# A change to a kernel

A Trainium2 kernel in Tile. Each change is traced through the code before it is run; then its result is given, and at the end why.

## The inputs

From the reference program:

~~~python
D_MODEL = 1024
BATCH = 1
SEQ = 1024
DEPTH = 2
GRID_W = 64
CTX_LEN = 256
N_EVEN = (DEPTH + 1) // 2
N_ODD = DEPTH // 2
NORM_EPS = 1e-6
A_HEADS = 12
A_KV_HEADS = 4
A_HEAD_DIM = 64
A_GROUP = A_HEADS // A_KV_HEADS
A_Q_W = A_HEADS * A_HEAD_DIM
A_KV_W = A_KV_HEADS * A_HEAD_DIM
ROPE_THETA = 10000.0
Q_BLOCK = 128
B_DIM = 512
B_CONV_WIDTH = 31
EVEN_IN = A_Q_W + 2 * A_KV_W + 2 * B_DIM
EVEN_MIX = A_Q_W + B_DIM
C_DIM = 512
C_ORDER = 2
C_SHORT = 3
C_EMB = 33
C_FILTER_HIDDEN = 64
C_FAST_DECAY = 0.3
C_SLOW_DECAY = 1.5
C_DECAY_TARGET = 1e-2
C_IN = (C_ORDER + 1) * C_DIM
D_HEADS = 4
D_KEY_DIM = 128
D_VAL_DIM = 128
D_FORGET = D_HEADS * D_KEY_DIM
D_DIM = D_HEADS * D_VAL_DIM
D_CHUNK = 32
D_IN = 3 * D_FORGET + 2 * D_DIM
ODD_IN = C_IN + D_IN
ODD_MIX = C_DIM + D_DIM
D_FF = 2816
FFN_CONV_WIDTH = 3
kernel_name = 'hybrid_dit_gqa_conformer_hyena_hgrn2'
~~~

The reference program's inputs, by name, type and shape:

~~~text
x: float32 [1, 1024, 1024]
c: float32 [1, 1024]
ctx: float32 [1, 256, 1024]
c_ctx: float32 [1024]
ada_w: float32 [2, 1024, 6144]
ada_b: float32 [2, 6144]
norm1_g: float32 [2, 1024]
norm2_g: float32 [2, 1024]
final_g: float32 [1024]
ev_w_in: float32 [1, 1024, 2304]
ev_q_gain: float32 [1, 64]
ev_k_gain: float32 [1, 64]
ev_conv_w: float32 [1, 31, 512]
ev_conv_b: float32 [1, 512]
ev_ln_g: float32 [1, 512]
ev_ln_b: float32 [1, 512]
ev_w_out: float32 [1, 1280, 1024]
od_w_in: float32 [1, 1024, 4096]
od_short_w: float32 [1, 3, 1536]
od_short_b: float32 [1, 1536]
od_filt_w1: float32 [1, 33, 64]
od_filt_b1: float32 [1, 64]
od_filt_w2: float32 [1, 64, 64]
od_filt_b2: float32 [1, 64]
od_filt_w3: float32 [1, 64, 2048]
od_filt_freq: float32 [1, 64]
od_hyena_skip: float32 [1, 2, 512]
od_lower_bound: float32 [2, 2, 512]
od_gnorm_g: float32 [1, 128]
od_w_out: float32 [1, 1024, 1024]
ffn_w_up: float32 [2, 1024, 5632]
ffn_conv_w: float32 [2, 3, 5632]
ffn_conv_b: float32 [2, 5632]
ffn_w_down: float32 [2, 2816, 1024]
~~~

## The kernel

This version passes the check below. Parts that the changes do not touch are left out, as marked.

~~~python
import math
from contextlib import ExitStack, contextmanager
import numpy as np
import concourse.bass as bass
import concourse.tile as tile
from concourse import mybir
from concourse.masks import make_identity
F32 = mybir.dt.float32
F32R = mybir.dt.float32r
AF = mybir.ActivationFunctionType
ALU = mybir.AluOpType
AX = mybir.AxisListType
PSUM = bass.MemoryType.PSUM
P = 128
D = 1024
KD = D // P
TC = 256
TL = 1024
T = TC + TL
# ... lines 20 to 25 left out
GAP = 15
UL = TC + GAP + TL
# ... lines 28 to 31 left out
        self.parts, self.at, self.n = [], {}, 0
    def add(self, name, a):
        a = np.asarray(a)
        assert a.shape[0] == P
        a = a.reshape(P, -1)
        self.at[name] = (self.n, a.shape[1])
        self.parts.append(a)
        self.n += a.shape[1]
# ... lines 40 to 55 left out
def constants():
# ... lines 57 to 105 left out
    st = np.zeros(T + 8, f32)
    st[0::32] = 1.0
    a["reset"] = np.ascontiguousarray(np.broadcast_to(st, (P, T + 8)))
    return a
def layout(i):
# ... lines 111 to 113 left out
    a["adaw"] = np.ascontiguousarray(
# ... lines 115 to 178 left out
class Side:
    def __init__(self):
        self.gens, self.owed = [], 0.0
    def add(self, g):
        self.gens.append(g)
    def run(self, us):
        self.owed += us
        while self.gens and self.owed > 0:
            try:
                self.owed -= next(self.gens[0])
            except StopIteration:
                self.gens.pop(0)
        if not self.gens:
            self.owed = 0.0
    def drain(self):
        self.run(1e9)
# ... lines 195 to 201 left out
class Kern:
    def __init__(self, tc, ctx, ins, at):
        self.tc, self.nc, self.ctx, self.i, self.at = tc, tc.nc, ctx, ins, at
        self.dbg = {}
    def pool(self, name, bufs=1, space=None, stack=None, side=None):
# ... lines 207 to 214 left out
    def setup(self):
# ... lines 216 to 221 left out
        self.st = self.pool("st", bufs=2)
# ... lines 223 to 240 left out
    def psum(self, name, nL, nb, ns=0):
# ... lines 242 to 245 left out
        if ns:
            self.s_ps()
# ... lines 248 to 250 left out
    def b_ps(self, name="bp", dt=F32):
        return self.ps.tile([P, 512], dt, name=name, tag="b", bufs=self.nb)
    def s_ps(self, name="sp"):
        return self.ps.tile([P, 512], F32, name=name, tag="s", bufs=self.ns)
    def a_ps(self, name="ap"):
        return self.ps.tile([P, 512], F32, name=name, tag="a", bufs=1)
    @contextmanager
    def later(self, n):
        p = self.tc.cur_priority
        self.tc.cur_priority = p + n
        yield
        self.tc.cur_priority = p
    def wunit(self, src, cols=1024):
        nc = self.nc
        raw = self.wp.tile([P, self.wu], F32, name="wraw", tag="wraw", bufs=self.nraw)
        hi = self.wp.tile([P, self.wu], F32R, name="whi", tag="whi", bufs=self.nw)
        lo = self.wp.tile([P, self.wu], F32R, name="wlo", tag="wlo", bufs=self.nw)
        nc.sync.dma_start(out=raw[:, :cols], in_=src)
        nc.scalar.copy(hi[:, :cols], raw[:, :cols])
        nc.gpsimd.tensor_tensor(out=lo[:, :cols], in0=raw[:, :cols], in1=hi[:, :cols].bitcast(F32),
                                op=ALU.subtract)
        return hi, lo
    def mm3(self, out, lh, ll, rh, rl, first, last):
        mm = self.nc.tensor.matmul
        mm(out, lhsT=lh, rhs=rh, start=first, stop=False)
        mm(out, lhsT=lh, rhs=rl, start=False, stop=False)
        mm(out, lhsT=ll, rhs=rh, start=False, stop=last)
    def silu_c(self):
        nc = self.nc
        self.sc = self.cst.tile([P, KD, 32], F32, name="sc")
        nc.vector.memset(self.sc, 0.0)
        nc.scalar.activation(self.sc[:, :, 0:2], self.col("cT", KD, 2), AF.Silu)
    def ada_set(self, l, s, buf, psf, N=1024, js=(0, 1, 2, 3)):
        for _ in self.ada_gen(l, s, buf, psf, N, js):
            pass
    def ada_gen(self, l, s, buf, psf, N, js=(0, 1, 2, 3)):
        nc = self.nc
        ps = psf("adaps")
        for k in range(KD):
            for a in range(0, 2048, N):
                if a // 512 not in js:
                    continue
                w = buf()[:, :N]
                nc.sync.dma_start(out=w, in_=self.i["adaw"][l, s, k, a // 1024][:, a % 1024:a % 1024 + N])
                for b in range(0, N, 512):
                    i = js.index((a + b) // 512)
                    nc.tensor.matmul(ps[32 * i:32 * i + 32, :], lhsT=self.sc[:, k, :],
                                     rhs=w[:, b:b + 512], start=(k == 0), stop=(k == KD - 1),
                                     tile_position=(0, 32 * i))
            yield 1.0
        R = 32 * len(js)
        sb = self.st.tile([P, 512], F32, name="adasb", tag="row", bufs=1)
        nc.scalar.copy(sb[:R], ps[:R])
        pt = psf("adapt")
        for b in range(4):
            nc.tensor.transpose(pt[:, b * R:(b + 1) * R], sb[:R, b * P:(b + 1) * P], self.ident[:R, :R])
        src = pt[:, :4 * R].rearrange("p (b j c) -> p j b c", b=4, c=32)[:, :, :, 0:2]
        bias = self.col(f"adab{l}", 48, 2)[:, s * 16:(s + 1) * 16, :].rearrange("p (j b) c -> p j b c", j=4)
# ... lines 309 to 318 stand in the diff
                nc.sync.dma_start(out=w, in_=self.i["adaw"][l, s, k, j // 2][:, j % 2 * 512:j % 2 * 512 + 512])
                for i, c in enumerate(cs):
                    f = self.sc[:, k, c:c + 1]
                    if k == 0 or pool:
                        t = pool() if k else a[i]
                        (nc.gpsimd if pool else nc.vector).tensor_scalar(out=t, in0=w, scalar1=f, scalar2=None, op0=ALU.mult)
                        if k:
                            self.add(a[i], a[i], t, pool=True)
                    else:
                        self.stt(a[i], w, f, a[i])
                yield 0.7 * len(cs)
            ps = psf("adv")
            n = len(cs)
            for b in range(4):
                for i in range(n):
                    nc.tensor.matmul(ps[:, b * n + i:b * n + i + 1], lhsT=a[i][:, b * P:(b + 1) * P],
                                     rhs=self.ones[:, 0:1], start=True, stop=True)
            m = slice(s * 16 + 4 * j, s * 16 + 4 * j + 4)
            self.add(self.modT[l][:, m, cs[0]:cs[-1] + 1], ps[:, :4 * n].rearrange("p (b c) -> p b c", c=n),
                     bias[:, m, cs[0]:cs[-1] + 1])
    def ada_A(self, l, j, ks=slice(0, KD), cs=(0, 1)):
        nc = self.nc
        m = self.modT[l][:, (1 + 3 * j) * KD:(2 + 3 * j) * KD, :]
        g = self.col(f"n{j + 1}g{l}")
        for c in cs:
            nc.vector.scalar_tensor_tensor(out=self.A[l][j][:, ks, c], in0=m[:, ks, c], scalar=1.0, in1=g[:, ks],
                                           op0=ALU.add, op1=ALU.mult)
    def mod(self, l, j, k, c):
        return self.modT[l][:, j * KD + k, c:c + 1]
    def rsqrt(self, ms, n):
        r = self.st.tile([P, n], F32, name="rs_r", bufs=10)
        self.nc.gpsimd.tensor_tensor(out=r, in0=ms, in1=self.mhalf[:, :n], op=ALU.pow)
        return r
    def ss_add(self, acc, x, k, N, scratch=None, last=False):
        sq = acc
        if k:
            sq = (scratch("sq") if scratch else self.st.tile([P, 512], F32, name="sq", tag="sq", bufs=3))[:, :N]
        self.nc.scalar.activation(sq, x, AF.Square)
        if k and not last:
            self.add(acc, acc, sq, pool=True)
        return sq
    def ss_finish(self, parts, N, count, psf=None, pb=None):
        nc = self.nc
        psf = psf or self.b_ps
        n = N // P
        sums = psf("sums")
        for j in range(n):
            for i, p in enumerate(parts):
                nc.tensor.matmul(sums[:, j:j + 1], lhsT=p[:, j * P:(j + 1) * P], rhs=self.ones[:, 0:1],
                                 start=(i == 0), stop=(i == len(parts) - 1))
        ms = self.st.tile([P, 4], F32, name="ms")
        nc.vector.tensor_scalar(out=ms[:, :n], in0=sums[:, :n], scalar1=1.0 / count, scalar2=EPS,
                                op0=ALU.mult, op1=ALU.add)
        r = self.rsqrt(ms[:, :n], n)
        pb = psf("rsb") if pb is None else pb
        for j in range(n):
            nc.tensor.transpose(pb[:, j * P:(j + 1) * P], r[:, j:j + 1].to_broadcast([P, P]), self.ident)
        return pb
    def rs_rows(self, chunks, N, count, psf=None, pb=None, scratch=None):
        acc = (scratch("acc") if scratch else self.st.tile([P, 512], F32, name="sq", tag="sq", bufs=3))[:, :N]
        for k, x in enumerate(chunks):
            sq = self.ss_add(acc, x, k, N, scratch, k == len(chunks) - 1)
        return self.ss_finish((acc, sq), N, count, psf, pb)
    TT = ((0, TC, 0), (TC, 512, 1), (TC + 512, 512, 1))
    TTL = ((0, 512, 1), (512, 512, 1))
    def norm_h(self, l, j, x, hh, hl, tts, pbs, fp=None, ks=range(KD)):
        nc = self.nc
        for (o, N, lat), pb in zip(tts, pbs):
            cc = 1 - lat
            for k in ks:
                if not fp:
                    t = self.st.tile([P, 512], F32, name="nt", tag="sq", bufs=3)[:, :N]
                else:
                    if k % 2 == 0:
                        tt = fp.tile([P, hh[0].shape[1]], F32, name="nt", tag="fc", bufs=2)
                    t = tt[:, k % 2 * 512:k % 2 * 512 + N]
                h, lo = hh[k][:, o:o + N], hl[k][:, o:o + N]
                nc.vector.scalar_tensor_tensor(out=t, in0=x[k][:, o:o + N], scalar=self.A[l][j][:, k, cc:cc + 1],
                                               in1=pb[:, :N], op0=ALU.mult, op1=ALU.mult)
                b = self.mod(l, 3 * j, k, cc)
                if k % 2:
                    nc.scalar.activation(t, t, AF.Identity, bias=b)
                    nc.scalar.copy(h, t)
                    self.add(lo, t, h.bitcast(F32), ALU.subtract, pool=True)
                else:
# ... lines 404 to 410 stand in the diff
        tiles = list(enumerate(tts))
        cuts = (0,) + tuple(c % len(tts) for c in cuts) + (len(tts),)
        for group in (tiles[a:b] for a, b in zip(cuts, cuts[1:])):
            ss = [accs(n)[:, :t[1][1]] for n, t in enumerate(group)]
            for m in range(KD):
                wk = weights(m)
                if len(group) == 1 and self.ns and m % 2:
                    ps = self.b_ps("pj")
                elif group[0][1][1] < 512 and len(group) == 1:
                    ps = self.s_ps("pj")
                else:
                    ps = self.lat_ps("pj")
                for n, (i, (o, N, lat)) in enumerate(group):
                    out = ps[:, 512 * n:512 * n + N]
                    for k in range(K):
                        lh, ll = wk(k)
                        self.mm3(out, lh, ll, hs[k][0][:, o:o + N], hs[k][1][:, o:o + N], k == 0, k == K - 1)
# ... lines 428 to 433 stand in the diff
                    pb = self.s_ps("rsb")
                pb = self.ss_finish((ss[n], sq[n]), N, D, pb=pb)
                if not self.ns:
                    r = self.wp.tile([P, 512], F32, name="rsr", tag="rsr", bufs=2)
                    self.nc.scalar.copy(r[:, :N], pb[:, :N])
                    pb = r
                pbs.append(pb)
        return pbs
    def split(self, hi, lo, src, dve=False):
        (self.nc.vector.tensor_copy if dve else self.nc.scalar.copy)(hi, src)
        self.nc.vector.tensor_tensor(out=lo, in0=src, in1=hi.bitcast(F32), op=ALU.subtract)
    def dense(self, wk, h, which=(0, 1)):
        lo = h[0][0].shape[1] - TL
        pc = self.b_ps("dc") if 0 in which else None
        pl = self.lat_ps("dl") if 1 in which else None
        K = len(h)
        if pc is not None:
            for k in range(K):
                lh, ll = wk(k)
                self.mm3(pc[:, :TC], lh, ll, h[k][0][:, :TC], h[k][1][:, :TC], k == 0, k == K - 1)
        if pl is not None:
            for n in range(2):
                o = lo + 512 * n
                for k in range(K):
                    lh, ll = wk(k)
                    self.mm3(pl[:, 512 * n:512 * n + 512], lh, ll, h[k][0][:, o:o + 512],
                             h[k][1][:, o:o + 512], k == 0, k == K - 1)
        return pc, pl
    def layer0(self):
        nc = self.nc
        self.nw, self.nraw, self.nb, self.nL = 3, 2, 2, 2
        keep = ExitStack()
        with ExitStack() as sa:
            hpool = self.pool("hA", stack=sa)
            ha = [[hpool.tile([P, TC + 512], F32R, name=f"h{m}{k}") for k in range(KD)] for m in "hl"]
            self.wp = self.pool("wpA", stack=sa)
            with ExitStack() as sx:
                xp = self.pool("xA", stack=sx, side="right")
                with ExitStack() as s0:
                    tp = self.pool("tA", stack=s0)
                    x = [xp.tile([P, T], F32, name=f"x{k}") for k in range(KD)]
                    def half(n):
                        self.ada_set(0, 0, lambda: tp.tile([P, 512], F32, name="adaw", tag="adaw", bufs=26), self.b_ps,
                                     512, (n, 2 + n))
                        self.ada_A(0, 0, slice(4 * n, 4 * n + 4))
                    acc = sq = tp.tile([P, T], F32, name="acc")
                    for k in range(KD):
                        nc.sync.dma_start(out=x[k], in_=self.i["xT"][k])
                        if k:
                            sq = tp.tile([P, T], F32, name="sq", tag="sq", bufs=2)
                        nc.scalar.activation(sq, x[k], AF.Square)
                        if k:
                            self.add(acc, acc, sq)
                    lat = self.lat_ps("rsl")
                    pbs = [None, lat[:, :512], lat[:, 512:]]
                    pbs = [self.ss_finish([acc[:, o:o + N]], N, D, pb=pb)
                           for pb, (o, N, _) in zip(pbs, self.TT)]
                    half(0)
                    ready = [self.glu(0, 1), self.glu(0, 0)]
                    half(1)
                hpool = self.pool("hB", stack=sa)
                adp = self.pool("adA", stack=sa)
                self.qkg, self.rgc, self.rgs = (adp.tile([P] + sh, F32, name=n) for n, sh in
                                                (("qkg", [2, 32, 2]), ("rgc", [8, 2, 32, 2]), ("rgs", [8, 2, 32, 2])))
                hb = [[hpool.tile([P, 512], F32R, name=f"h{m}{k}") for k in range(KD)] for m in "hl"]
                hh, hl = ([Two(*p) for p in zip(ha[i], hb[i])] for i in range(2))
                for n in range(2):
                    self.norm_h(0, 0, x, hh, hl, self.TT, pbs, ks=range(4 * n, 4 * n + 4))
            if "h0" in self.dbg:
                for k in range(KD):
                    nc.sync.dma_start(out=self.dbg["h0"][k], in_=hh[k].parts[0].bitcast(F32))
            h = list(zip(hh, hl))
            c2 = self.pool("cvB", stack=keep, side="right")
            c1 = self.pool("cvA", stack=sa, side="right")
            self.rope_tables(c1)
            conv = [None] * 4
# ... lines 510 to 516 stand in the diff
                if c is not None:
# ... lines 518 to 524 stand in the diff
                    nc.sync.dma_start(out=self.dbg["z"][b, i], in_=zs[b][i])
        self.pss.close()
        self.oc = ExitStack()
        with ExitStack() as sb:
            early = self.attention_all(zs, sb, conv, c2, side, keep)
        self.ws = ExitStack()
        self.wp = self.pool("wp", stack=self.ws)
        self.psum("ps0", 2, 2, 2)
        self.nraw = 2
        for nm, c0, n in (("att", 0, 6), ("cy", 6, 4)):
            if nm in self.dbg:
                for c in range(n):
                    nc.sync.dma_start(out=self.dbg[nm][c], in_=self.od[c0 + c])
        self.xs = ExitStack()
        xp = self.pool("xp", stack=self.xs)
        with ExitStack() as sc:
            oh = self.pool("oh", stack=sc)
            order = (6, 7, 8, 9, 0, 1, 2, 3, 4, 5)
            x = [xp.tile([P, T], F32, name=f"x{k}") for k in range(KD)]
            def unit(m):
                return self.wunit(self.i["wo0"][m].rearrange("p k c -> p (k c)"))
            def unit_tail(m):
# ... lines 547 to 552 stand in the diff
            def weights(m):
                nonlocal tail
                if ready:
                    w = ready.pop()
                else:
                    if m % 4 == 0:
                        tail = unit_tail(m)
                    w = unit(m)
                tl = tail
                def wk(i):
                    k = order[i]
                    if k < 8:
                        return tuple(t[:, k * P:(k + 1) * P] for t in w)
                    a = ((m % 4) * 2 + k - 8) * P
                    return tuple(t[:, a:a + P] for t in tl)
# ... lines 568 to 580 stand in the diff
    def l0_conv(self, c, h, c1, c2, side, ready):
        nc = self.nc
        wg = ready.pop(0) if ready else self.glu(c, 1)
        pg = self.dense(lambda k: tuple(t[:, k * P:(k + 1) * P] for t in wg), h)
        u = (c1 if c < 2 else c2).tile([P, UL], F32, name="u", tag="u", bufs=2)
        uc, ul = u[:, :TC], u[:, TC + GAP:]
        nc.vector.memset(u[:, TC:TC + GAP], 0.0)
        nc.scalar.activation(uc, pg[0][:, :TC], AF.Sigmoid)
        nc.scalar.activation(ul, pg[1], AF.Sigmoid)
        side.run(self.RC)
        wa = ready.pop(0) if ready else self.glu(c, 0)
        pa = self.dense(lambda k: tuple(t[:, k * P:(k + 1) * P] for t in wa), h)
        nc.vector.tensor_tensor(out=uc, in0=pa[0][:, :TC], in1=uc, op=ALU.mult)
        nc.vector.tensor_tensor(out=ul, in0=pa[1], in1=ul, op=ALU.mult)
        side.run(self.RC)
        if c in self.DEFER:
            return u
        acc = c2.tile([P, UL], F32, name=f"conv{c}")
        side.add(self.conv_taps(c, u, acc, c2))
        return acc
    def conv_taps(self, c, u, acc, pool):
        nc = self.nc
        w = self.col("cw", 4, CW)
        nc.vector.tensor_scalar(out=acc, in0=u, scalar1=w[:, c, 15:16], scalar2=self.col("cb")[:, c:c + 1],
                                op0=ALU.mult, op1=ALU.add)
        taps = [j for j in range(CW) if j != 15]
        n = self.PTAPS[c]
        pt = taps[::len(taps) // n][:n] if n else []
        if n:
            acc2 = pool.tile([P, UL], F32, name="acc2", tag="acc2", bufs=1)
            nc.gpsimd.memset(acc2, 0.0)
        for j in pt + [j for j in taps if j not in pt]:
            s = j - 15
            a, b = max(0, -s), min(UL, UL - s)
            if j in pt:
                t = pool.tile([P, UL], F32, name="ctap", tag="ctap", bufs=3)
                nc.scalar.activation(t[:, a:b], u[:, a + s:b + s], AF.Copy, scale=w[:, c, j:j + 1])
                nc.gpsimd.dma_start(out=acc2[:, a:b], in_=t[:, a:b], accum_op=ALU.add)
            else:
                for o in range(a, b, self.VCUT):
                    e = min(b, o + self.VCUT)
                    self.stt(acc[:, o:e], u[:, o + s:e + s], w[:, c, j:j + 1], acc[:, o:e])
            yield 0.3 if j in pt else 1.45
        if n:
            self.add(acc, acc, acc2)
        if "conv" in self.dbg:
            nc.sync.dma_start(out=self.dbg["conv"][c], in_=acc)
    def rope_tables(self, pool):
        nc = self.nc
        g = self.qkg
        nc.sync.dma_start(out=g.rearrange("p a d e -> p (a d e)"), in_=self.i["qkg"])
        nc.vector.tensor_scalar(out=g[:, 0], in0=g[:, 0], scalar1=0.125, scalar2=None, op0=ALU.mult)
        cs, sn = (pool.tile([P, 8, 32], F32, name=n, tag="z", bufs=8) for n in ("rcos", "rsin"))
        nc.sync.dma_start(out=cs, in_=self.i["rcos"])
        nc.sync.dma_start(out=sn, in_=self.i["rsin"])
        for i in range(2):
            for e in range(2):
                self.add(self.rgc[:, :, i, :, e], cs, g[:, i, :, e].unsqueeze(1).to_broadcast([P, 8, 32]), ALU.mult)
# ... lines 639 to 641 left out
    def l0_block(self, blk, h, pool, side):
# ... lines 643 to 645 left out
        for i in range(2):
            d = self.dr.tile([P, 5, 256], F32, name=f"zd{blk}{i}")
            out.append(d)
            for jj in range(5):
# ... lines 650 to 661 left out
                side.run(self.RV if blk == 4 else self.RB)
# ... lines 663 to 667 left out
                ms = self.st.tile([P, 4], F32, name="qkms", bufs=10)
# ... lines 669 to 676 left out
                if j < 2:
                    for hs, a, n in qk:
                        self.add(zr[:, hs], zr[:, hs], self.qkg[:, a].unsqueeze(1).to_broadcast([P, n, 32, 2]), ALU.mult)
                else:
                    t0 = pool.tile([P, 4, 32, 2], F32, name="rt0", tag="rt0", bufs=2)
                    for hs, a, n in qk:
                        sn, cs = (t[:, j - 2, a].unsqueeze(1).to_broadcast([P, n, 32, 2]) for t in (self.rgs, self.rgc))
                        self.add(t0[:, hs], zr[:, hs, :, ::-1], sn, ALU.mult)
                        self.add(zr[:, hs], zr[:, hs], cs, ALU.mult)
# ... lines 686 to 690 left out
    def load_split(self, pool, srcs, n, cut, bufs=4):
        out = []
        a = 0
        for b in cut:
            for k, src in enumerate(srcs):
# ... lines 696 to 698 left out
                y = pool.tile([P, cut[0]], F32, name="ysrc", tag="ysrc", bufs=bufs)[:, :b - a]
# ... lines 700 to 707 left out
    def ysrc(self, pool):
        return pool.tile([P, TC + 512], F32, name="ysrc", tag="ysrc", bufs=2)
    def load_early(self, pool, chunks):
        for src, (hi, lo) in chunks:
            for a, b in ((0, TC + 512), (TC + 512, T)):
                y = self.ysrc(pool)[:, :b - a]
# ... lines 714 to 719 left out
    def l0_ln(self, conv, pool):
        nc = self.nc
        def scratch(name):
            return pool.tile([P, UL], F32, name=name, tag="ctap", bufs=3)[:, :512]
        def psf(name):
            return self.pa.tile([P, 512], F32, name=name, tag="pt", bufs=self.npt)
        for (o, N, lat) in self.TT:
            oc = o + GAP * lat
            mu = psf("mu")
# ... lines 729 to 734 left out
            pb = self.rs_rows([conv[c][:, oc:oc + N] for c in range(4)], N, 512, psf, scratch=scratch)
            yield 2.0
            for c in range(4):
                t = scratch("nt")
# ... lines 739 to 752 left out
    def attention_all(self, zs, sb, conv, pool, side, keep):
# ... lines 754 to 764 left out
        more = Side()
# ... lines 766 to 768 left out
        at, n = 0.0, 0
# ... lines 770 to 790 left out
        for c in self.DEFER:
            u = conv[c]
            conv[c] = ab.tile([P, UL], F32, name=f"conv{c}")
# ... lines 794 to 798 left out
        for _, _, g, gen in steps:
            if g == seen:
                seen += 1
                if g % 2 == 0:
                    side.drain()
# ... lines 804 to 807 left out
                if g in (3, 5, 7):
                    if early is None:
                        more.drain()
                        keep.close()
                        oc = self.pool("ocs", stack=self.oc, side="right")
                        self.ysrc(oc)
# ... lines 814 to 818 left out
            side.run(self.SIDE)
            more.run(self.MORE)
        more.drain()
        while self.late:
            self.late.pop(0)()
# ... lines 824 to 831 left out
    def stack_gen(self, g, zs, gr):
# ... lines 833 to 846 left out
        for (j0, n) in ((0, 2), (2, 4), (6, 4)):
# ... lines 848 to 859 left out
            cs = slice(j0 * P, (j0 + n) * P)
            for s in range(5):
# ... lines 862 to 865 left out
                nc.scalar.copy(q[:, s, cs] if s < 3 else k1[:, cs] if s == 3 else k2[:, cs], pt[:, :n * P])
# ... lines 867 to 872 left out
        at = ((0, TL), (T + TC, T))
# ... lines 874 to 896 left out
    def value_steps(self, u, state):
# ... lines 898 to 905 left out
        for b in range(nb):
# ... lines 907 to 915 left out
            pl = self.st.tile([P, 512], F32R, name="pl", tag="sq", bufs=3)
# ... lines 917 to 940 left out
            if len(self.late) > self.DELAY:
                self.late.pop(0)()
            yield
    npr, DELAY = 4, 2
    def ffn(self, l, x, h, which=(0, 1), side=None):
        nc = self.nc
        def up(f):
            cs = []
            for vg in range(2):
# ... lines 950 to 952 left out
                c = self.fp.tile([P, W], F32, name="fc", tag="fc", bufs=2)
# ... lines 954 to 964 left out
                cs.append(c)
            v, g = cs
            nc.scalar.activation(g, g, AF.Silu)
            nc.vector.tensor_tensor(out=v, in0=v, in1=g, op=ALU.mult)
            gh, gl = ((self.gp or self.fp).tile([P, v.shape[1]], F32R, name="gs", tag="gs", bufs=4) for _ in range(2))
# ... lines 970 to 976 left out
        def up_last(f):
# ... lines 978 to 988 left out
            def ends(vg, out, ps):
                N = out.shape[1]
# ... lines 991 to 993 left out
            g = self.fp.tile([P, W], F32, name="fc", tag="fc", bufs=2)
# ... lines 995 to 1003 left out
            gs = [(self.gp or self.fp).tile([P, W], F32R, name="gs", tag="gs", bufs=4) for _ in range(2)]
            if 0 in which:
                v = self.fp.tile([P, W], F32, name="fc", tag="fc", bufs=2)[:, :o]
# ... lines 1007 to 1015 left out
            vs = [self.st.tile([P, 512], F32, name="fv", tag="sq", bufs=3)[:, :H] for _ in range(2)]
# ... lines 1017 to 1026 left out
        for f in range(NF):
            fs.append((up_last if f == NF - 1 else up)(f))
            if side:
                side.run(8.5)
# ... lines 1031 to 1033 left out
        if side:
            side.drain()
        return self.project(lambda m: lambda k: tuple(t[:, m * P:(m + 1) * P] for t in w[k]), fs[NF - 2:], x, l, 5,
                            self.TT if 0 in which else self.TTL,
                            lambda n: self.fp.tile([P, 512], F32, name="ssacc", tag=("tot", "w3h")[n]),
                            cuts=range(1, len(which) + 1))
    def add(self, out, a, b, op=ALU.add, pool=False):
        (self.nc.gpsimd if pool else self.nc.vector).tensor_tensor(out=out, in0=a, in1=b, op=op)
# ... lines 1042 to 1045 left out
    def radix_fwd(self, x, pool, n2=3, n4=3, nab=2, pmp=False):
        N = x.shape[-1]
# ... lines 1048 to 1088 left out
    def radix_inv(self, Y, pool, n2=3, n4=3, t2="r2", t4="r4"):
        N = Y.shape[-1]
# ... lines 1091 to 1103 left out
        al, be, bg = tmp(2), tmp(2), tmp(2)
# ... lines 1105 to 1150 left out
    def filters(self, fp):
        nc = self.nc
        CN = 256
        self.sdd = [[self.dr.tile([P, 8, 512], F32, name=f"sdd{o}{i}") for i in range(2)] for o in range(2)]
        self.invd = self.dr.tile([P, 2, 512], F32, name="invd")
        def tmp(name, p=P, dt=F32):
            return self.st.tile([p, 512], dt, name=name, tag="sq", bufs=3)
        hd = self.dr.tile([P, TL], F32, name="hd")
        w12 = fp.tile([64, 128], F32, name="w12", tag="fhs", bufs=2)
# ... lines 1160 to 1162 left out
        c2 = float(np.float32(2 * math.pi - 6.28125))
        c3 = float(2 * math.pi - 6.28125 - c2)
        pi = float(np.nextafter(np.float32(math.pi), np.float32(0)))
        for n in range(2):
# ... lines 1167 to 1169 left out
            for li in range(2):
                ps = self.s_ps("fps")
# ... lines 1172 to 1178 left out
                for cc in (c1, c2, c3):
# ... lines 1180 to 1183 left out
            hs = tmp("fhs", P, F32R)
            nc.scalar.copy(hs[0:64], arg)
            nc.vector.tensor_tensor(out=hs[64:128], in0=arg, in1=hs[0:64].bitcast(F32), op=ALU.subtract)
            nc.sync.dma_start(out=hd[:, c], in_=hs.bitcast(F32))
            yield 2.0
        for o in range(2):
            for hf in range(2):
                cs = slice(hf * CN, hf * CN + CN)
                wraw = tmp("w3r").rearrange("p (a b) -> p a b", a=2)
                nc.sync.dma_start(out=wraw, in_=self.i["fw3"][:, o * 1024:(o + 1) * 1024]
                                  .rearrange("p (a b) -> p a b", a=2)[:, :, cs])
                w3h, w3l = (fp.tile([P, 2, CN], F32R, name=m, tag=m) for m in ("w3h", "w3l"))
                nc.scalar.copy(w3h, wraw)
                nc.gpsimd.tensor_tensor(out=w3l, in0=wraw, in1=w3h.bitcast(F32), op=ALU.subtract)
                tot = fp.tile([P, 512], F32, name="tot", tag="tot")
                for j in range(8):
                    dec = fp.tile([P, CN], F32, name="dec", tag="dec", bufs=2)
                    nc.sync.dma_start(out=dec, in_=self.i["decay"][:, j, cs])
                    hst = fp.tile([P, P], F32R, name="hst", tag="fhs", bufs=2)
                    nc.gpsimd.dma_start(out=hst, in_=hd[:, j * P:(j + 1) * P])
                    ps = self.s_ps("hps")
                    for i, w in enumerate((w3h, w3l)):
# ... lines 1206 to 1210 left out
                    if j == 0:
                        nc.vector.memset(fb[0:1, 1, :], 0.0)
                        nc.scalar.activation(tot, flat, AF.Abs)
                    else:
                        ab = tmp("abs")
                        nc.scalar.activation(ab, flat, AF.Abs)
                        self.add(tot, tot, ab, pool=True)
                    sd = tmp("fsd").rearrange("p (a b) -> p a b", a=2)
                    for im, op in enumerate((ALU.add, ALU.subtract)):
                        self.add(sd[:, im], fb[:, 0], fb[:, 1], op)
                        nc.sync.dma_start(out=self.sdd[o][im][:, j, cs], in_=sd[:, im])
                    yield 1.8
                l1b = self.s_ps("l1b")
                nc.tensor.matmul(l1b, lhsT=self.ones, rhs=tot, start=True, stop=True)
                inv = fp.tile([P, CN], F32, name="inv", tag="dec", bufs=2)
# ... lines 1226 to 1228 left out
                nc.sync.dma_start(out=self.invd[:, o, cs], in_=inv)
                yield 2.5
    def spectra(self, sp):
        nc = self.nc
        CN = 256
        self.spd = [[self.dr.tile([17, P, CN], F32, name=f"spd{o}{h}") for h in range(2)] for o in range(2)]
        for o in range(2):
            for hf in range(2):
                cs = slice(hf * CN, hf * CN + CN)
                skb = sp.tile([P, CN], F32, name="skb", tag="skb", bufs=2)
                nc.sync.dma_start(out=skb, in_=self.i["skipb"][o][:, cs])
                inv = sp.tile([P, CN], F32, name="inv", tag="inv", bufs=2)
                nc.sync.dma_start(out=inv, in_=self.invd[:, o, cs])
                for im in range(2):
                    x = sp.tile([P, 8, CN], F32, name="sdx", tag="sdx", bufs=2)
                    nc.sync.dma_start(out=x, in_=self.sdd[o][im][:, :, cs])
                    for u, t in self.radix_fwd(x, sp, 2, 1, 2):
# ... lines 1246 to 1254 left out
                        ps = self.s_ps("sps")
# ... lines 1256 to 1265 left out
    def l1_setup(self):
# ... lines 1267 to 1275 left out
        t = self.lbt = self.st.tile([P, 6, 8], F32, name="lbt", bufs=1)
# ... lines 1277 to 1287 left out
    def l1_values(self, h, sg, side):
        nc = self.nc
        for n in range(4):
            ws = [self.wunit(self.i["w1t"][n, hf].rearrange("p k m -> p (k m)")) for hf in range(2)]
            cs = slice((n % 2) * 256, (n % 2) * 256 + 256)
            for j in range(0 if n < 2 else 2, NT):
# ... lines 1294 to 1299 left out
                if n < 2:
                    nc.scalar.copy(s, ps[:, :256])
                    nc.sync.dma_start(out=self.id_[:, j, cs], in_=s)
                else:
                    nc.scalar.activation(s, ps[:, :256], AF.Silu)
                    nc.sync.dma_start(out=self.gd[:, j - 2, cs], in_=s)
                side.run(2.6)
# ... lines 1307 to 1328 left out
    def l1_project_qf(self, h, sg, side):
        nc = self.nc
        t = self.lbt
        for c in range(4):
# ... lines 1333 to 1336 left out
            side.run(9.5)
            for d in range(2):
# ... lines 1339 to 1346 left out
                side.run(12.0)
    def f_ps(self, name, bufs=1):
        return self.psf.tile([P, 512], F32, name=name, tag=name, bufs=bufs)
    def h_ps(self, name, bufs=1):
        return self.psh.tile([P, 512], F32, name=name, tag=name, bufs=bufs)
    def fft_conv(self, o, hf, x, fp):
        nc = self.nc
        CN = 256
        inv = self.radix_inv(x, fp, 3, 3, "i2", "i4")
        next(inv)
        for u, t in self.radix_fwd(x, fp, 3, 1, 3, True):
            df, di = (fp.tile([P, 4, P], F32, name=n, tag=n, bufs=3) for n in ("df", "di"))
            nc.sync.dma_start(out=df, in_=self.i["dft1"][u])
            nc.sync.dma_start(out=di, in_=self.i["dft2"][u])
            S = fp.tile([P, 3, CN], F32, name="spc", tag="spc", bufs=2)
# ... lines 1362 to 1368 left out
            y = fp.tile([P, 2, CN], F32, name="yy", tag="yy", bufs=2)
            w = fp.tile([P, 2, CN], F32, name="yw", tag="yw", bufs=2)
# ... lines 1371 to 1380 left out
            B = fp.tile([P, 2, CN], F32, name="bs", tag="bs", bufs=4)
            nc.scalar.copy(B, Bp)
            inv.send((u, B))
    def hyena_half(self, hf, fp, st):
        nc = self.nc
        CN = 256
        cs = slice(hf * CN, hf * CN + CN)
        if st == 0:
            z = self.z1[hf] = fp.tile([P, 8, CN], F32, name="xin", tag="xin", bufs=2)
            nc.sync.dma_start(out=z, in_=self.vd[0][:, :, cs])
        z = self.z1[hf]
        self.fft_conv(st, hf, z, fp)
        if st == 0:
            for j in range(8):
                x1 = fp.tile([P, CN], F32, name="x1", tag="x1", bufs=2)
                nc.sync.dma_start(out=x1, in_=self.vd[1][:, j, cs])
                self.add(z[:, j], z[:, j], x1, ALU.mult, pool=True)
            return
        for c in range(2):
            ch = 2 * hf + c
            x2 = fp.tile([P, TL], F32, name="x2", tag="x2", bufs=2)
# ... lines 1402 to 1437 left out
    def hgrn_out(self, h, hp, oacc):
        nc = self.nc
        ec = slice(h * P, (h + 1) * P)
        sq = hp.tile([P, 8, P], F32, name="osq", tag="hg", bufs=1)
        nc.scalar.activation(sq, oacc, AF.Square)
        ms = self.st.tile([P, 8], F32, name="oms")
        nc.vector.tensor_reduce(out=ms, in_=sq, op=ALU.add, axis=AX.X)
        gs = hp.tile([P, 8, P], F32, name="gs", tag="hg", bufs=1)
        nc.sync.dma_start(out=gs, in_=self.gd[:, :, ec])
        self.add(gs, gs, self.gn.unsqueeze(1).to_broadcast([P, 8, P]), ALU.mult, pool=True)
        nc.vector.tensor_scalar(out=ms, in0=ms, scalar1=1.0 / P, scalar2=EPS, op0=ALU.mult, op1=ALU.add)
        r = self.rsqrt(ms, 8)
        self.add(oacc, oacc, r.unsqueeze(2).to_broadcast([P, 8, P]), ALU.mult, pool=True)
        self.add(oacc, oacc, gs, ALU.mult, pool=True)
# ... lines 1452 to 1458 left out
    def hgrn_dir(self, h, d, hp, q, v, oacc):
# ... lines 1460 to 1482 left out
        D = self.st.tile([P, 5, NT], F32, name="hD")
# ... lines 1484 to 1491 left out
        self.add(E, E, q, ALU.mult, pool=True)
# ... lines 1493 to 1556 left out
    def layer1(self, x, pbs):
# ... lines 1558 to 1562 left out
        with ExitStack() as s1:
            h1 = self.pool("h1", stack=s1, side="right")
            hl_ = [[h1.tile([P, TL], F32R, name=f"hl{i}{k}") for k in range(KD)] for i in range(2)]
            with ExitStack() as sa:
                h1c = self.pool("h1c", stack=sa, side="right")
                hc_ = [[h1c.tile([P, TC], F32R, name=f"hc{i}{k}") for k in range(KD)] for i in range(2)]
                hs = [[Two(c, l) for c, l in zip(hc_[i], hl_[i])] for i in range(2)]
                self.norm_h(1, 0, x, hs[0], hs[1], self.TT, pbs, self.fp)
# ... lines 1571 to 1574 left out
                side = Side()
                side.add(self.spectra(sp))
                hs = list(zip(*hs))
                self.l1_setup()
                self.l1_project_qf(hs, sg, side)
                self.l1_values(hs, sg, side)
                side.drain()
# ... lines 1582 to 1602 left out
        fp = self.pool("fft", stack=sf, side="right")
        self.psf = self.pool("ps2", space=PSUM, stack=sf, side="right")
        self.z1 = [None, None]
        for n in range(4):
            self.hyena_half(n % 2, fp, n // 2)
# ... lines 1608 to 1616 left out
        self.wp = self.pool("wp1", stack=self.ws)
        with ExitStack() as s3:
# ... lines 1619 to 1622 left out
            hs = self.load_split(yp, self.yd[:4], TL, (512, TL))
            def weights(m):
                w = ready.pop(0) if ready else unit(m)
                return lambda k: tuple(t[:, k * P:(k + 1) * P] for t in w)
            pbs = self.project(weights, hs, x, 1, 2, self.TTL,
                               lambda n: yp.tile([P, 512], F32, name="ssacc", tag="ssacc", bufs=2),
                               lambda n: yp.tile([P, 512], F32, name=n, tag="ssq", bufs=3))
        return x, pbs
    def wo1(self, m, half):
        return self.i["wo1"][m].rearrange("p k c -> p (k c)")[:, 512 * half:512 * half + 512]
    def l1_out_hgrn(self):
        nc = self.nc
        xs = self.pool("xq")
        with ExitStack() as s:
            self.ps = self.pool("psd", space=PSUM, stack=s)
            self.nw, self.nraw, self.nL, self.wu = 2, 2, 2, 512
            self.wp = self.pool("wpd", stack=s)
            yp = self.pool("ypd", stack=s)
            hs = self.load_split(yp, self.yd[4:], TL, (512, TL), 2)
            x = []
            for m in range(KD):
                xm = xs.tile([P, TL], F32, name=f"x{m}")
                nc.sync.dma_start(out=xm, in_=self.xd[m])
                x.append(xm)
                wh, wl = self.wunit(self.wo1(m, 1), 512)
                ps = self.lat_ps("pj")
                for o in (0, 512):
                    for k in range(4):
                        c = slice(k * P, k * P + P)
                        self.mm3(ps[:, o:o + 512], wh[:, c], wl[:, c], hs[k][0][:, o:o + 512], hs[k][1][:, o:o + 512],
                                 k == 0, k == 3)
                    t = yp.tile([P, 512], F32, name="pa", tag="pa", bufs=2)
                    nc.scalar.activation(t, ps[:, o:o + 512], AF.Identity, scale=self.mod(1, 2, m, 0))
                    self.add(xm[:, o:o + 512], xm[:, o:o + 512], t, pool=True)
        self.wu = 1024
        return x
    wu = 1024
    gp = None
    def final(self, x, out, pbs):
        nc = self.nc
        fp = self.pool("fin")
        for (o, N, _), pb in zip(self.TTL, pbs):
            for k in range(KD):
                t = fp.tile([P, 512], F32, name="ft", tag="ft", bufs=4)
                nc.vector.scalar_tensor_tensor(out=t, in0=x[k][:, o:o + N], scalar=self.col("fing")[:, k:k + 1],
                                               in1=pb, op0=ALU.mult, op1=ALU.mult)
                nc.sync.dma_start(out=out[k][:, o:o + N], in_=t)
def build(tc, ctx, ins, out, at, dbg=None, upto=None):
    k = Kern(tc, ctx, ins, at)
    k.dbg = dbg or {}
    k.setup()
    nc = tc.nc
    k.silu_c()
    x, pbs = k.layer0()
    if "xm" in k.dbg:
        for m in range(KD):
            nc.sync.dma_start(out=k.dbg["xm"][m], in_=x[m])
    if upto == "mix0":
        k.xs.close()
        k.ws.close()
        return
    k.ada_A(0, 1)
    with ExitStack() as s:
        hh, hl = zip(*k.two_parts(KD, "h", s))
        k.fs = ExitStack()
# ... lines 1688 to 1693 stand in the diff
                               lambda i: k.fp.tile([P, 512], F32, name="adacc", tag=("tot", "w3h")[i]), k.s_ps))
        side.add(k.filters(k.fp))
        pbs = k.ffn(0, x, list(zip(hh, hl)), side=side)
    if "x0" in k.dbg:
        for m in range(KD):
            nc.sync.dma_start(out=k.dbg["x0"][m], in_=x[m])
    if upto == "l0":
        k.fs.close()
        k.xs.close()
        k.ws.close()
        return
    x, pbs = k.layer1(x, pbs)
    if "x1m" in k.dbg:
        for m in range(KD):
            nc.sync.dma_start(out=k.dbg["x1m"][m], in_=x[m])
    if upto == "mix1":
        return
    k.ada_A(1, 1, cs=(0,))
    with ExitStack() as s:
        hp = k.pool("h3", stack=s, side="right")
        hh = [hp.tile([P, TL], F32R, name=f"hh{i}") for i in range(KD)]
        hl = [hp.tile([P, TL], F32R, name=f"hl{i}") for i in range(KD)]
        k.norm_h(1, 1, x, hh, hl, k.TTL, pbs)
        k.ws.close()
        k.wp = k.pool("wpF", stack=s, side="right")
        k.gp = k.pool("gp", stack=s, side="right")
        k.fp = k.pool("fp1", stack=s)
        pbs = k.ffn(1, x, list(zip(hh, hl)), (1,))
    k.final(x, out, pbs)
_OUT = ((KD, P, TL), "float32")
def kernel(**inputs):
    import concourse.bacc as bacc
    from concourse.bass_utils import run_bass_kernel_spmd
    arrays, at = layout(inputs)
    nc = bacc.Bacc("TRN2", target_bir_lowering=False, num_devices=1)
    feed, ins = {}, {}
    for name, a in arrays.items():
        feed["in_" + name] = a
        ins[name] = nc.dram_tensor("in_" + name, a.shape, mybir.dt.from_np(a.dtype), kind="ExternalInput").ap()
    out = nc.dram_tensor("out_dram", _OUT[0], F32, kind="ExternalOutput").ap()
    with tile.TileContext(nc, schedule_with_timeline_sim=True) as tc, ExitStack() as ctx:
        build(tc, ctx, ins, out, at)
    r = run_bass_kernel_spmd(nc, [feed], core_ids=[0])
    y = r.results[0]["out_dram"]
    return np.ascontiguousarray(y.reshape(D, TL).T).reshape(1, TL, D)
~~~

## The check

Each version is built for the chip and then run in the instruction-level simulator with its race detector on. The run must end, and the outputs must be finite and agree with the reference within bounds. A version can fail by a data race, a semaphore race, a deadlock, NaN or inf, wrong values, a read of memory that it has not written, or a refusal by the build. The simulator fills memory that was never written with NaN and refuses most reads of bytes that still belong to an earlier tile. Tile gives a tile its slot at its first write; tiles of one tag take their slots in the order in which the code first writes them, while other ready work may be reordered; a deadlock over slots is found when the kernel is built. The race detector takes semaphore waits and drains, with what follows from them, as order. Queue order serves between TensorE's matmuls and transposes, except in the row-tile case below; on another engine it does not order a compute instruction's write after an earlier compute instruction's read, whatever the distance. It also counts as data races, when nothing orders them, two engines on one PSUM bank and 32-partition quadrant, reads included; two matmuls from different row tiles of one tiling mode into one bank and quadrant; and two Pool instructions in which different Q7 cores both read or both write the same 16 partitions, the cores being counted from each operand's start partition. A wait on an engine's compute instruction covers its earlier compute instructions. Most reads of SBUF or PSUM bytes last written under another tensor's name are refused, padding included.

## Change 1, to the kernel above

~~~diff
--- before.py
+++ after.py
@@ -309,10 +309,10 @@
         dst = self.modT[l][:, s * 16:(s + 1) * 16, :].rearrange("p (j b) c -> p j b c", j=4)
         for i, j in enumerate(js):
             nc.vector.tensor_tensor(out=dst[:, j], in0=src[:, i], in1=bias[:, j], op=ALU.add)
-    def ada_vec(self, l, s, cs, wbuf, acc, psf, pool=None):
+    def ada_vec(self, l, s, cs, wbuf, acc, psf, pool=None, js=(0, 1, 2, 3)):
         nc = self.nc
         bias = self.col(f"adab{l}", 48, 2)
-        for j in range(4):
+        for j in js:
             a = [acc(i) for i in range(len(cs))]
             for k in range(KD):
                 w = wbuf()
@@ -404,7 +404,7 @@
                     nc.scalar.activation(h, t, AF.Identity, bias=b)
                     nc.vector.scalar_tensor_tensor(out=lo, in0=t, scalar=b, in1=h.bitcast(F32),
                                                    op0=ALU.add, op1=ALU.subtract)
-    def project(self, weights, hs, x, l, j, tts, accs, scratch=None, cuts=(-1,)):
+    def project(self, weights, hs, x, l, j, tts, accs, scratch=None, cuts=(-1,), side=None):
         K = len(hs)
         pbs = []
         sq = [None, None]
@@ -428,6 +428,8 @@
                     xt = x[m][:, o:o + N]
                     self.stt(xt, out, self.mod(l, j, m, 1 - lat), xt)
                     sq[n] = self.ss_add(ss[n], xt, m, N, scratch, m == KD - 1)
+                if side:
+                    side.run(self.OSIDE)
             for n, (i, (o, N, lat)) in enumerate(group):
                 pb = None
                 if self.ns and i < 2:
@@ -510,7 +512,7 @@
             side = Side()
             self.od = [self.dr.tile([P, T], F32, name=f"od{c}") for c in range(10)]
             zs = [None] * 5
-            ada = [(0, 1), (0, 2)]
+            ada = [(0, 1)]
             for blk, c in ((None, 0), (None, 1), (None, 2), (4, 3), (0, None), (1, None), (2, None), (3, None)):
                 if blk is not None:
                     zs[blk] = self.l0_block(blk, h, c1, side)
@@ -518,7 +520,8 @@
                     conv[c] = self.l0_conv(c, h, c1, c2, side, ready)
                 if ada and (blk, c) in self.ADA:
                     with self.later(400):
-                        self.ada_set(*ada.pop(0), lambda: c2.tile([P, UL], F32, name="adaw", tag="ctap", bufs=3), self.a_ps)
+                        self.ada_set(*ada.pop(0), lambda: c2.tile([P, UL], F32, name="adaw", tag="ctap", bufs=3), self.a_ps,
+                                     js=(0, 1))
         if "z" in self.dbg:
             for b in range(5):
                 for i in range(2):
@@ -547,6 +550,12 @@
                 return self.wunit(self.i["wo0t"][m // 4].rearrange("p m k c -> p (m k c)"))
             tail = unit_tail(0)
             ready = [unit(0)]
+            side = Side()
+            for s, js in ((1, (2, 3)), (2, (0, 1))):
+                side.add(self.ada_vec(0, s, (0, 1),
+                                      lambda: self.st.tile([P, 512], F32, name="adaw", tag="sq", bufs=3),
+                                      lambda i: oh.tile([P, 512], F32, name="adacc", tag="ysrc", bufs=2),
+                                      self.s_ps, js=js))
             hs = early + self.load_split(oh, [self.od[k] for k in order[7:]], T, (512, TC + 512, T), 2)
             for k in range(KD):
                 nc.sync.dma_start(out=x[k], in_=self.i["xT"][k])
@@ -568,13 +577,15 @@
                 return wk
             pbs = self.project(weights, hs, x, 0, 2, self.TT,
                                lambda n: oh.tile([P, 512], F32, name="ssacc", tag="ssacc", bufs=2),
-                               lambda n: oh.tile([P, 512], F32, name=n, tag="ssq", bufs=2))
+                               lambda n: oh.tile([P, 512], F32, name=n, tag="ssq", bufs=2), side=side)
+            side.drain()
         self.oc.close()
         return x, pbs
+    OSIDE = 3.6
     PTAPS = (8, 8, 0, 0)
     VCUT = 1300
     DEFER = ()
-    ADA = ((None, 0), (None, 1))
+    ADA = ((None, 0),)
     RB, RV, RC = 0.75, 2.0, 12.0
     def glu(self, c, g):
         return self.wunit(self.i["wglu"][c, g].rearrange("p k m -> p (k m)"))
@@ -1688,6 +1699,9 @@
         k.fp = k.pool("fp", stack=k.fs)
         k.norm_h(0, 1, x, hh, hl, k.TT, pbs)
         side = Side()
+        bufs = (lambda: k.st.tile([P, 512], F32, name="adaw", tag="sq", bufs=3),
+                lambda i: k.fp.tile([P, 512], F32, name="adacc", tag=("tot", "w3h")[i]), k.s_ps)
+        side.add(k.ada_vec(0, 2, (0, 1), *bufs, js=(2, 3)))
         for n in range(3):
             side.add(k.ada_vec(1, n, (0,) if n else (0, 1),
                                lambda: k.st.tile([P, 512], F32, name="adaw", tag="sq", bufs=3),
~~~

### Trace

1. The hunks, in order.
   - `ada_vec` gains `js`, and its loop becomes `for j in js`. It touches `modT[l]` columns `s*16+4*j` to `+4`.
   - `project` gains `side=None`.
   - Inside `project`, after the tile loop of each `m`: `side.run(self.OSIDE)`.
   - `ada` shrinks to `[(0, 1)]`, and its `ada_set` call gets `js=(0, 1)`. PSUM tag "a", SBUF tag "ctap".
   - `layer0` creates a `Side` with two `ada_vec` generators: (s=1, js 2,3) and (s=2, js 0,1). Buffers: st "sq" (3), `oh` "ysrc" (2), PSUM "s".
   - The `project` call receives `side`, then `side.drain()` follows; `OSIDE = 3.6`; `ADA` shrinks.
   - In `build`, `ada_vec(0, 2, ..., js=(2, 3))` is added to the ffn side.

2. `ada_set` with js=(0,1), N=1024: a=0 gives a//512=0, accepted; b=0 and 512 give i=0 and 1. a=1024 gives 2, skipped. Rows 0 to 63 of `ps` are written. R=64; `sb[:R]`, `ident[:R, :R]`, and `pt` columns 0 to 255, viewed as b=4, j=2, c=32. `dst[:, j]` gets j=0 and 1, columns 16 to 23. Every row copied out was written. `half` already uses two-entry `js` with the same arithmetic. The shapes close here.

3. Coverage of `modT[0]` (48 columns). s=0 comes from `half`. Columns 16-23 come from `ada_set`; 24-31 from the first generator (16+8 to 16+15); 32-39 from the second; 40-47 from the build hunk. Who reads them? `project(..., l=0, j=2)` reads `mod(0,2,m)`, 16-23, written during the attention-side loop. `norm_h(0,1)` reads 24-31 as bias, and `ada_A(0,1)` reads (1+3)*8=32 to 39. `ffn` reads 40-47 with j=5: in `down` from f=2 on, when three `side.run(8.5)` have carried the first generator past its 16 yields of 1.4, and in its last projection, which `if side: side.drain()` precedes. Each column has a writer in program order before its reader, so no read of unwritten bytes appears.

4. Could the SBUF tags misfit? `load_split(oh, ..., (512, TC + 512, T), 2)` makes "ysrc" tiles of [P, 512], two buffers; the accumulators are [P, 512] too, two per j. Load tiles are first written earlier, because `hs` is formed before `project` runs the side. Each j's pair is read by the eight "adv" column matmuls and then free. In "sq", each `w` is consumed by two vector ops, and `project` passes `scratch` so `ss_add` takes none of "sq". No SBUF cycle arises as long as the "adv" matmuls can run.

5. Can the "adv" matmuls get their PSUM? `self.psum("ps0", 2, 2, 2)` gives ns=2, and `s_ps` uses tag "s" with `bufs=self.ns`: two slots. Other users of "s" inside this `project`: with default `cuts=(-1,)`, `cuts` is (0, 2, 3), hence group 1 holds tiles 0 and 1, group 2 holds tile 2. "pj" for group 1 has len 2, so `lat_ps`. For group 2, N=512, odd m takes `b_ps`, even m `lat_ps`. So "pj" never takes "s" here.
   At the end of group 1, still inside the group loop, `if self.ns and i < 2: pb = self.s_ps("rsb")` runs for i=0 and i=1. Both "s" slots are then taken. `if not self.ns` is false, so no copy to SBUF is made; the PSUM tiles themselves go into `pbs`.

6. When are those two released? `pbs` is returned by `layer0` and read in `build` by `k.norm_h(0, 1, x, hh, hl, k.TT, pbs)`, as `in1=pb[:, :N]`, in the same instruction that takes `scalar=self.A[l][j][:, k, cc:cc + 1]` with l=0, j=1. So the last reader of each "rsb" needs `A[0][1]`, which `k.ada_A(0, 1)` forms from `modT[0]` 32-39.

7. Which "adv" tiles come before the "rsb" pair in code order? Each `yield` costs 0.7*2=1.4; each j has 8 yields. The side is run eight times in group 1.
   - m=0: owed 3.6, three nexts, owed -0.6.
   - After m=3: 14.4 owed in all, 11 nexts.
   - After m=7: 28.8 in all, ceil(28.8/1.4)=21 nexts.
   Next 9 issues "adv" for (s=1, j=2) and the first k of j=3. The 17th counted next first finishes generator 1 with "adv" for (s=1, j=3); StopIteration deducts nothing, and generator 2 starts. Nexts 17 to 24 are k=0..7 of (s=2, j=0). Its "adv" is issued by next 25. Only 21 happen in group 1. So two "adv" tiles precede the "rsb" pair and two follow it.

8. Group 2, m=0: 32.4 in all, 24 nexts (33.6 used, owed -1.2). m=1: 36.0 in all, 26 nexts, so next 25 falls here, and `psf("adv")` asks for the third-from-last "s" ordering place: after "rsb" 0 and "rsb" 1. The last "adv", for (s=2, j=1), needs next 33: 8 runs more give 57.6 in all, past the total 44.8, so it too falls in group 2.
   The (s=2, j=0) "adv" tile needs a slot of tag "s". Both are held by "rsb" until `norm_h(0, 1)` reads them. That read waits for `A[0][1]`. `ada_A(0, 1)` waits for the `self.add` into `modT[0]` columns 32-35, which reads this very "adv" tile. The chain closes on itself.

9. Could reordering open it? First writes of one tag keep code order, so "adv" cannot move in front of "rsb". Could one "rsb" be released without `A[0][1]`? `norm_h` is its only reader after `ss_finish`, and every k of it carries `A[l][j]`. Could the earlier "adv" tiles leave a spare slot? There are two slots in all, and both "rsb" tiles take them. Nothing printed opens a third. The release, then, can never come.

10. The remaining place: the build hunk's `ada_vec(0, 2, ..., js=(2, 3))` is queued after `norm_h`, uses "tot"/"w3h" as its accumulators and "s" in PSUM; `norm_h` there has already been written, so its "s" request follows the release. `tensor_scalar` and `stt` with SBUF operands and `matmul` from `ones` into PSUM are unchanged forms. Nothing further arises there.

11. Weighing: the `modT` arithmetic and the SBUF tags hold. The PSUM tag "s" forms a cycle independent of schedule: "rsb" waits for `norm_h`, `norm_h` for `A[0][1]`, that for "adv", and "adv" for "rsb" to leave. Slot deadlocks are found when the kernel is built, before any run. The forecast is a deadlock.

Verdict before the run: it deadlocks (chance of passing: 4 in 100).

### Result

The version deadlocked.

~~~text
DeadlockException: Deadlock detected!
Tile adacc_10357 (needed by I-10361, InstTensorScalarPtr from kernel.py::324) is waiting for a slot of tag 'ysrc' of pool 'oh' (bufs=2); all of that tag's slots are held by adacc_10123, adacc_10124.
Tile adaw_10412 (needed by I-10413, InstDMACopy from kernel.py::319) is waiting for a slot of tag 'sq' of pool 'st' (bufs=3); all of that tag's slots are held by adaw_10359, adaw_10363, adaw_10408.
Tile adv_10347 (needed by I-10348, InstMatmult from kernel.py::334) is waiting for a slot of tag 's' of pool 'ps0' (bufs=2); all of that tag's slots are held by rsb_10218, rsb_10230.
Tile whi_11123 (needed by I-11126, InstTensorCopy from kernel.py::269) is waiting for a slot of tag 'whi' (without tag= or offset=, a tile's tag is its name) of pool 'wp' (bufs=3); all of that tag's slots are held by whi_10826, whi_10913, whi_11036.
Tile wraw_11338 (needed by I-11341, InstDMACopy from kernel.py::268) is waiting for a slot of tag 'wraw' (without tag= or offset=, a tile's tag is its name) of pool 'wp' (bufs=2); all of that tag's slots are held by wraw_11122, wraw_11251.
If the tiles on a line above must be live at the same time, raise bufs= for their tag or give some of them another tag.
  line 1748, in kernel: with tile.TileContext(nc, schedule_with_timeline_sim=True) as tc, ExitStack() as ctx:
~~~

## Trying a fix

Step 8 found this: adv_10347 is the (s=2, j=0) tile behind rsb_10218 and rsb_10230 in tag 's'. adacc_10357 and adaw_10412 queue behind it. All four "adv" tiles must precede the first "rsb", so OSIDE must exceed 32*1.4/8 = 5.6.

~~~diff
--- before.py
+++ after.py
@@ -582,5 +582,5 @@
         self.oc.close()
         return x, pbs
-    OSIDE = 3.6
+    OSIDE = 5.8
     PTAPS = (8, 8, 0, 0)
     VCUT = 1300
~~~

Eight runs in group 1 now owe 46.4. After 32 yields 1.6 is left, so the second generator finishes, and its last "adv" comes before the first "rsb". Then ada_A(0, 1) waits for nothing behind the pair, and norm_h can release it. Group 2 finds an empty side. No space is added. What remains is a second fault the deadlock hid, perhaps in left-out lines of the ffn side; that risk looks small. Chance of passing: 88 in 100.

The patched version passed the check.

The run confirms that the slot cycle is gone and that no second fault shows in the check; the patched version was not run on a chip. The patch cures the fault by moving the side work that the change had placed in group 2 into group 1, so `side` is empty in group 2. "OSIDE must exceed" 5.6 holds only for a repair by pacing: a `side.drain()` before the `rsb` loop would also put the four `adv` tiles first.

## Why change 1 failed

The rule is the check's own: tiles of one tag are first written in code order, so a tile cannot pass earlier ones that hold every slot, and a cycle arises when their last reader needs its result. Before the change, `ada_set` formed columns 32 to 39 of `modT[0]` ahead of the attention, with PSUM tag `a`. Inside this `project`, tag `s` then held only the two `rsb` tiles, and `ada_A(0, 1)` waited for nothing behind them.

On a chip. The build stops while the instructions are being ordered, so no program exists and nothing reaches a chip.

The trace in hindsight. Steps 5 to 8 decided it. The counts of 3, 11, 21, 24 and 26 yields and the 25th and 33rd hold on recount.

Step 8 is false where it says `adv` asks for "the third-from-last "s" ordering place". The order in this `project` is two `adv`, two `rsb`, two `adv`, so that request is the fifth of six, second from last; the cycle is unaffected.

The runs bear out the condition in step 4: the `ysrc` and `sq` waits stood beside the blocked `adv`, and both were gone in the patched version, which left those tags as they were.

To carry over. When background work is paced into a loop and shares a tag, in PSUM or SBUF, with tiles that outlive the loop and can hold all its slots, count the yields to see which requests come after those tiles, then check whether their last reader needs the work still queued.
